# A change to a kernel

A Trainium2 kernel in raw Bass. Each change is traced through the code before it is run; then its result is given, and at the end why.

## The inputs

From the reference program:

~~~python
D_MODEL = 1024
BATCH = 1
SEQ = 512
DEPTH = 1
HEAD_DIM = 64
MIX_WIDTH = D_MODEL
ATTN_WIDTH = MIX_WIDTH // 2
FOURIER_WIDTH = MIX_WIDTH - ATTN_WIDTH
N_FOURIER_GROUPS = FOURIER_WIDTH // HEAD_DIM
N_Q_HEADS = ATTN_WIDTH // HEAD_DIM
Q_PER_KV = 4
N_KV_HEADS = N_Q_HEADS // Q_PER_KV
KV_WIDTH = N_KV_HEADS * HEAD_DIM
IN_PROJ_WIDTH = FOURIER_WIDTH + ATTN_WIDTH + 2 * KV_WIDTH
WINDOW = 128
BLOCK = 128
N_BUCKETS = 32
MAX_DISTANCE = 128
N_EXPERTS = 16
CAPACITY_FACTOR = 2
D_EXPERT = 1024
N_ADA = 6
EPS = 1e-6
DEPTH_2 = 2
BLOCK_Q = 128
NORM_EPS = 1e-6
MLA_HEADS = 8
MLA_Q_RANK = 256
MLA_KV_RANK = 128
MLA_NOPE = 64
MLA_ROPE = 32
MLA_V = 64
ROPE_BASE = 10000.0
DIFF_HEADS = 4
DIFF_QK = 64
DIFF_V = 2 * DIFF_QK
DIL_CONFIGS = ((128, 1), (512, 4), (2048, 16))
DIL_GROUPS = len(DIL_CONFIGS)
DIL_HEADS_PER_GROUP = 4
SB_HEADS = 4
D_FF = 2816
CONV_WIDTH = 3
EVEN_IN = sum(EVEN_SPLITS)
EVEN_OUT = MLA_HEADS * MLA_V + DIFF_HEADS * DIFF_V
SB_QKV = SB_HEADS * HEAD_DIM
def setup_inputs(seed=0):
    out = dict(first_inputs(seed))
    for name, value in second_inputs(seed + 1).items():
        if name != "x":
            out[name + "_2"] = value
    return out
def setup_inputs(seed=0):
    import zlib
    import numpy as np
    out = dict(_drawn_inputs(seed))
    spreads = {}
    factors = {'norm_mix_g': 8.0,
     'norm_ffn_g': 5.161,
     'b_fourier': 2.827,
     'q_norm_g': 8.0,
     'k_norm_g': 8.0,
     'sink': 8.0,
     'ev_cq_g_2': 6.716,
     'ev_ckv_g_2': 3.635,
     'ev_lam_k2_2': 34.176,
     'ffn_conv_b_2': 16.749,
     'ev_lam_q1_2': 8.0,
     'ev_lam_k1_2': 8.0,
     'ev_lam_q2_2': 5.296,
     'ev_subln_g_2': 8.0,
     'ev_post_g_2': 6.221,
     'od_pre_g_2': 5.303,
     'od_post_g_2': 6.708,
     'ffn_pre_g_2': 3.275,
     'ffn_post_g_2': 4.685}
    for name, (base, spread) in spreads.items():
        noise = np.random.default_rng([zlib.crc32(name.encode()), seed]).standard_normal(out[name].shape)
        drawn = base * np.exp(spread * noise) if base else spread * noise
        out[name] = __import__('jax').numpy.asarray(drawn.astype(out[name].dtype))
    for name, factor in factors.items():
        out[name] = (out[name] * factor).astype(out[name].dtype)
    return out
~~~

## The kernel

This version passes the check below. Parts that the changes do not touch are left out, as marked.

~~~python
import math
from contextlib import ExitStack
import numpy as np
import concourse.bass as bass
from concourse import mybir
F32 = mybir.dt.float32
F32R = mybir.dt.float32r
ALU = mybir.AluOpType
ACT = mybir.ActivationFunctionType
AX_X = mybir.AxisListType.X
P = 128
S = 512
TT = S // P
D = 1024
DT = D // P
HD = 64
EPS = 1e-6
NEG = -1e30
N_HEADS, KV_HEADS = 8, 2
# ... lines 20 to 35 left out
RING = 6
SLAB = 2048
# ... lines 38 to 48 left out
    at = {}
# ... lines 50 to 105 left out
    at, w = {}, 0
    for name, v in table.items():
        at[name] = (w, v.shape[1])
# ... lines 109 to 116 left out
def build(nc, t, out, CONST_AT):
    VEC = vec_columns()
    with ExitStack() as ctx:
# ... lines 120 to 122 left out
        def sem(name):
            if name not in sems:
                sems[name] = ctx.enter_context(nc.semaphore(name))
            return sems[name]
        def alias(name, shape, before=0, dtype=F32R):
            with ExitStack() as tmp:
                if before:
                    tmp.enter_context(nc.sbuf_tensor(f"{name}_before", [P, before], F32))
                return tmp.enter_context(nc.sbuf_tensor(name, shape, dtype))
# ... lines 132 to 135 left out
        xT = sb("xT", [P, DT, S])
        h_high = alias("h_high", [P, DT, S])
        hT = sb("hT", [P, DT, S])
        const = sb("const", [P, t["const"].shape[1]])
        vec = sb("vec", [P, len(VEC_GROUPS) * P])
        mod = sb("mod", [P, 48])
# ... lines 142 to 144 left out
        norm_area = alias("norm_area", [P, SLAB], dtype=F32)
        ff_split0 = alias("ff_split0", [P, 2, S])
        square = sb("square", [P, SQ, S])
        root = sb("root", [P, S])
        ff_split1 = alias("ff_split1", [P, 2, S])
        rstd = sb("rstd", [P, 2, S])
        normed = rstd
        WORK = 20000
        LOW_EV, LOW_OD, LOW_FF = 0, 2 * 6 * S + TT * 12 * HD + 4 * S + TT * SB_H * HD, (FT + 8) * S
        low_ev, low_od, low_ff = (alias(f"low_{n}", [P, DT, S], at) for n, at in (("ev", LOW_EV), ("od", LOW_OD), ("ff", LOW_FF)))
        MOE_AT = 7168 + 2 * DT * N_EXP + 3 * TT * N_EXP + N_EXP + TT + 8 + 3 * TT * P
# ... lines 156 to 161 stand in the diff
        bias_dram = nc.dram_tensor("bias_rows", (N_HEADS, BIAS_W), F32, kind="Internal").ap()
        def cst(name):
            a, w = CONST_AT[name]
# ... lines 165 to 167 left out
        assert CONST_AT["dil2"][0] + S == MASKS + SLAB
        ident, ones, head_ones = cst("ident"), cst("ones"), cst("head_ones")
        rel, causal = cst("rel"), cst("causal")
        ymix = hT
        def col(name, i=0):
            return vec[:, VEC[name] + i:VEC[name] + i + 1]
        class Area:
            def __init__(self, at=0):
                self.at = at
            def take(self, *shape):
                n = int(np.prod(shape))
                v = work[:, self.at:self.at + n]
                self.at += n
                assert self.at <= WORK, self.at
                if len(shape) == 1:
                    return v
                names = "abcd"[:len(shape)]
                return v.rearrange(f"p ({' '.join(names)}) -> p {' '.join(names)}",
                                   **{x: s for x, s in zip(names, shape)})
# ... lines 187 to 197 left out
        a = Area()
        x_tok = a.take(TT, D)
        vec_row = a.take(len(VEC_GROUPS), P)
        lam_b = a.take(4, HD)
# ... lines 202 to 207 stand in the diff
        k1 = a.take(S)
        v1 = a.take(TT, P)
        fold = a.take(2, 2, S)
# ... lines 211 to 220 stand in the diff
        s1 = Area(s_at).take(3, 2, 1 + 3 * P)
        a = Area()
        h_tok = a.take(TT, D)
        b = Area(a.at)
# ... lines 225 to 288 left out
        slabs = []
        MOE_N = 24 * PAIRS
        HIGH_SLOTS, TAIL_SLOTS, H_SLOTS = (RING, RING + 1), range(RING + 2, RING + 6), (RING + 6, RING + 7)
        CONST_SLOT, NORM_SLOT = RING + 8, RING + 9
        N_SLOTS = RING + 10
        EARLY = 6
        slot_loaded = [sem(f"slot{i}_loaded") for i in range(N_SLOTS)]
# ... lines 296 to 299 left out
        def slot_of(g):
            if g < EARLY:
                return (*TAIL_SLOTS, *HIGH_SLOTS)[g]
            if not moe_at or g < moe_at[0]:
                return (g - EARLY) % RING
            if g < moe_at[0] + MOE_N:
                return moe_slots[(g - moe_at[0]) % N_SLOTS]
            return late_slots[(g - moe_at[0] - MOE_N) % RING]
# ... lines 308 to 331 left out
        def viewed(words, shape):
            g = len(slabs)
            shape_of[g] = (words, shape)
            return shape(slab_view(g)[:, 0:words])
        def plan_cols(w, c0, n, used, count):
            kt = w.shape[0] // P
            v = viewed(kt * n, lambda x: x.rearrange("p (k n) -> p k n", k=kt))
            g = plan([(v, w[:, c0:c0 + n].rearrange("(k p) n -> p k n", p=P))], used, count)
            return g, v
        def plan_rows(w, k0, nk, used, count):
            n = w.shape[1]
            v = viewed(nk * n, lambda x: x.rearrange("p (k n) -> p k n", k=nk))
            g = plan([(v, w[k0 * P:(k0 + nk) * P, :].rearrange("(k p) n -> p k n", p=P))], used, count)
            return g, v
        def loaded(eng, g):
# ... lines 347 to 357 stand in the diff
            return len(split_slabs) - len(gvs)
        def high_of(n, words):
            return w_third[:, 0:words] if high_place[n] == 2 else w_high[:, high_place[n], 0:words]
        def halves(g):
            n = split_slabs.index(g)
            words, shape = shape_of[g]
            return shape(high_of(n, words)), shape(ring_low[:, slot_of(g), 0:words])
        def ready_pe(pe, g):
            if g in split_slabs:
                pe.wait_ge(sem("split_low"), split_slabs.index(g) + 1)
            else:
                loaded(pe, g)
        def split_act(act, n):
# ... lines 371 to 380 stand in the diff
            g = split_slabs[n]
            dve.wait_ge(sem("split_high"), n + 1)
            words = shape_of[g][0]
            dve.tensor_tensor(ring_low[:, slot_of(g), 0:words], slab_view(g)[:, 0:words], high_of(n, words).bitcast(F32),
                              ALU.subtract).then_inc(sem("split_low"), 1)
        w_ada = t["w_ada"][0]
        ada_w = []
        def plan_ada(c):
            for k in range(DT):
                v = slab_view(len(slabs))
                ada_w.append((plan([(v, w_ada[P * k:P * k + P, SLAB * c:SLAB * c + SLAB])], sem("ada_used"), len(ada_w) + 1), v))
        plan_ada(0)
        w_in = t["w_in"][0]
# ... lines 394 to 405 stand in the diff
            plan_ada(c)
        w_out = t["w_out"][0]
        out1_w = []
        for j in range(4):
            v = slab_view(len(slabs)).rearrange("p (k n) -> p k n", k=DT)
            cs = slice(256 * j, 256 * j + 256)
            pieces = [(v[:, 0:4, :], w_out[0:S, cs].rearrange("(k p) n -> p k n", p=P))]
            for b in range(2):
                r0 = S + 256 * b
                pieces.append((v[64 * b:64 * b + 64, 4:8, :],
                               w_out[r0:r0 + 256, cs].rearrange("(k p) n -> p k n", p=HD)))
            out1_w.append((plan(pieces, sem("out1_done"), 2 * (j + 1)), v))
        MOE_0 = len(slabs)
# ... lines 419 to 438 left out
        for m in range(MOE_N):
            v = slab_view(len(slabs)).rearrange("p (k n) -> p k n", k=2)
            moe_w.append((plan([(v, moe_source(m // 24, m % 24))], sem("moe_used"), m + 1), v))
        late_slots += sorted(range(RING), key=lambda n: slot_holds[n])
        high_free = [slot_holds[n] - MOE_0 + 1 for n in HIGH_SLOTS]
        ew = t["ev_w_in_2"][0]
        ev_cq = plan_cols(ew, 0, 256, sem("evin_done"), 2)
        ev_kv = plan_cols(ew, 256, 160, sem("evin_done"), 4)
        ev_dq = [plan_cols(ew, 416 + 256 * j, 256, sem("evin_done"), 4 + 2 * (j + 1)) for j in range(2)]
        ev_dk = [plan_cols(ew, 928 + 256 * j, 256, sem("evin_done"), 8 + 2 * (j + 1)) for j in range(2)]
        ev_dv = [plan_cols(ew, 1440 + 256 * j, 256, sem("evin_done"), 12 + TT * (j + 1)) for j in range(2)]
        ev_uq = plan_cols(t["ev_w_uq_2"][0], 0, 768, sem("mlaq_done"), MLA_H)
        ev_ukv = plan_cols(t["ev_w_ukv_2"][0], 0, 1024, sem("mlak_done"), MLA_H + TT)
        ev_out = [plan_cols(t["ev_w_out_2"][0], 256 * j, 256, sem("out2_done"), 2 * (j + 1)) for j in range(4)]
        def plan_ffn(i):
            up, down = [], []
            wu, wd = t["ffn_w_up_2"][i], t["ffn_w_down_2"][i]
            for j in range(FT):
# ... lines 457 to 459 left out
                up.append((plan(pieces, sem("up_done"), 2 * FT * i + 2 * (j + 1)), v))
            for j in range(FT // 2):
                down.append(plan_rows(wd, 2 * j, 2, sem("down_used"), FT * i + 2 * (j + 1)))
# ... lines 463 to 465 left out
        od_qk = [plan_cols(ow, 256 * j, 256, sem("odin_done"), 2 * (j + 1)) for j in range(6)]
        od_v = [plan_cols(ow, 1536 + 256 * j, 256, sem("odin_done"), 12 + TT * (j + 1)) for j in range(3)]
        od_sqk = [plan_cols(ow, 2304 + 256 * j, 256, sem("odin_done"), 24 + 2 * (j + 1)) for j in range(2)]
# ... lines 469 to 475 stand in the diff
        OD_SPLIT = split(OD_SLABS, third=2)
        UP_SPLIT[1], DOWN_SPLIT[1] = split(ffn_w[1][0], third=2), split(ffn_w[1][1])
        def half(v, i, n=HD):
            return v[n * (i % 2):n * (i % 2) + n]
        class Unit:
            def __init__(self, kind, segs, vals, out, pair, lead=0):
                self.kind, self.segs, self.vals, self.out, self.pair, self.lead = kind, segs, vals, out, pair, lead
                self.width = sum(w for _, w in segs)
# ... lines 484 to 522 left out
        class Attention:
# ... lines 524 to 541 left out
            def multiplied(self, u):
                return sem("att_pv"), self.first + u + 1
            def out(self, u):
# ... lines 545 to 547 left out
                return sem("att_out"), self.first - self.late0 + u + 1 - late
# ... lines 549 to 602 left out
        def attention_act(act, att):
            units, s = att.units, att.s
            n, u0 = len(units), att.first
            def exponents(u):
                act.wait_ge(sem("att_max"), u0 + u + 1)
                w = units[u].lead + units[u].width
                for r in range(2):
                    row = s[:, u % att.bufs, r, 0:w]
                    act.activation(row, row, ACT.Exp, bias=st_neg[:, u % 4, r:r + 1], accum_out=st_den[:, u % 4, r:r + 1])                       .then_inc(sem("att_exp"), 1)
            def turned(u):
                at = att.turned(u - 1)[1] if u else att.chunk0
                for c, (r, j0, m) in enumerate(units[u].chunks):
# ... lines 615 to 617 left out
                    act.activation(att.pt[u % 2][r][:, P * j0:P * (j0 + m)],
                                   bank[TURN_BANKS[(at + c - att.chunk0) % 2]][:, 0:P * m], ACT.Copy).then_inc(sem("att_pt"), 1)
            def out(u):
                o = bank[att.out_banks[u % len(att.out_banks)]]
                act.wait_ge(*att.multiplied(u))
                if units[u].kind == "late":
                    act.activation(spread_rec[:, u % 2, :], o[:, P:2 * P], ACT.Copy).then_inc(sem("att_spread"), 1)
                else:
                    act.activation(units[u].out, o[:, 0:P], ACT.Copy).then_inc(sem("att_out"), 1)
# ... lines 627 to 635 left out
        def attention_dve(dve, mark, att, before_unit=None):
# ... lines 637 to 640 left out
            for step in range(n + 3):
# ... lines 642 to 674 left out
                if 0 <= v < n and units[v].kind != "late":
# ... lines 676 to 678 left out
                    if x.kind == "minus":
# ... lines 680 to 682 left out
                        dve.scalar_tensor_tensor(p0, p1, rec[:, 1:2], p0, ALU.mult, ALU.add).then_inc(sem("att_probs"), 2)
# ... lines 684 to 692 left out
        BEFORE = {x[0]: tuple(sum(y[c] for y in NORMS[:i]) for c in range(1, 4)) for i, x in enumerate(NORMS)}
# ... lines 694 to 704 left out
        SUM_BANK, SPREAD_BANK = 6, 7
        def wide_step(name, what):
            (at,) = [e for e, steps in WIDE_STEPS.items() if what in steps[name]]
            steps = WIDE_STEPS[at]
            return sem(at), sum(len(steps[n]) for n in WIDE[:WIDE.index(name)]) + steps[name].index(what) + 1
# ... lines 710 to 712 left out
        def route_step(name):
            (at,) = [e for e, steps in ROUTE_STEPS.items() if name in steps]
            return sem(at), ROUTE_STEPS[at].index(name) + 1
        def scaled(name, n=1):
            return sem("norm_scaled"), BEFORE[name][2] + n
        X_TOKEN_BANK, OUT_TOKEN_BANK = ((7, 0), (1, 2)), ((3, 4), (5, 6))
        def added(name, k=DT):
            return sem("x_added"), DT * POST.index(name) + k
# ... lines 721 to 725 left out
        def rms_root(act, name, norms, n):
            act.wait_ge(sem("norm_summed"), BEFORE[name][0] + sum(len(x[0]) for x in norms[:n + 1]))
            if n >= 2:
                act.wait_ge(*scaled(name, n - 1))
            act.activation(rstd[:, n % 2, :], bank[6 + n % 2][:, :], ACT.Sqrt, scale=norms[n][2], bias=eps_col)\
               .then_inc(sem("norm_root"), 1)
        def rms_sum(pe, name, norms, n):
            s0, n0, _ = BEFORE[name]
            srcs, m, _ = norms[n]
# ... lines 735 to 748 left out
            e.then_inc(sem("norm_scaled"), 1)
        def wide_square(act, name, k, x):
            act.activation(squared(name, k), x, ACT.Square).then_inc(sem("wide_squared"), 1)
        def wide_part(act, name):
            act.wait_ge(*wide_step(name, "second"))
            act.activation(WIDE_PART, bank[SUM_BANK][:, :], ACT.Copy).then_inc(wide_step(name, "part")[0], 1)
        def wide_root(act, name):
            act.wait_ge(*wide_step(name, "sums"))
            act.activation(sqrt_col, bank[SUM_BANK][:, 0:TT], ACT.Sqrt, scale=1.0 / D, bias=eps_col)\
               .then_inc(wide_step(name, "root")[0], 1)
        def root_table(act):
            act.activation(idle_col, eps_col, ACT.Sqrt)
        def wide_keep(act, name):
            act.wait_ge(*wide_step(name, "spread"))
            act.activation(root[:, :], bank[SPREAD_BANK][:, :], ACT.Copy).then_inc(wide_step(name, "kept")[0], 1)
        def wide_sum(pe, name, ks):
            pe.wait_ge(sem("wide_squared"), DT * WIDE.index(name) + ks[-1] + 1)
# ... lines 766 to 769 left out
            mm.then_inc(wide_step(name, "first" if ks[0] == 0 else "second")[0], 1)
# ... lines 771 to 773 left out
        def token_sums(pe, name, last):
# ... lines 775 to 778 left out
            if last:
                pe.wait_ge(sem("wide_squared"), DT * WIDE.index(name) + DT)
# ... lines 781 to 784 left out
        def wide_inverse(dve, name):
            dve.wait_ge(*wide_step(name, "root"))
            dve.reciprocal(inverse_col, sqrt_col).then_inc(sem("wide_inverse"), 1)
        def inverted(name):
            return sem("wide_inverse"), WIDE.index(name) + 1
        def wide_spread(pe, name):
            pe.wait_ge(*inverted(name))
            for i in range(TT):
                mm = pe.matmul(bank[SPREAD_BANK][:, P * i:P * i + P], inverse_col[:, i:i + 1].to_broadcast([P, P]), ident, start=True,
                               stop=True)
            mm.then_inc(wide_step(name, "spread")[0], 1)
# ... lines 796 to 802 stand in the diff
            dve.wait_ge(*wide_step(name, "spread"))
            t0 = DT * POST.index(name)
            for k in range(DT + 1):
                if k < DT:
                    if k >= 2:
                        dve.wait_ge(*added(name, k - 1))
                    dve.scalar_tensor_tensor(normed[:, k % 2, :], src[:, k, :], gain(k), bank[SPREAD_BANK][:, :], ALU.mult, ALU.mult)\
# ... lines 810 to 814 left out
        def gained(name, k):
            return sem("x_gained"), DT * LATE.index(name) + k
        def gain_x_act(act, name, ready, gain, third, behind=0):
            root_table(act)
            for k in range(DT + behind):
                if k < DT:
                    act.wait_ge(*ready(k))
                    act.activation(h_high[:, k, :], xT[:, k, :], ACT.Copy, scale=gain(k)).then_inc(sem("x_gained"), 1)
# ... lines 823 to 835 left out
        def start_late_pe(pe, step, name, tiles, early, sums):
# ... lines 837 to 846 left out
            for k in range(DT):
                pe.wait_ge(*gained(name, k + 1))
                for i, (g, st, mv, m, w) in enumerate(tiles):
                    if k == 0:
                        pe.wait_ge(sem("split_high"), split_slabs.index(g) + 1)
# ... lines 852 to 857 left out
            for k in range(DT):
                pe.wait_ge(sem("x_low"), DT * LATE.index(name) + k + 1)
# ... lines 860 to 885 left out
        QK_AT = 2 * TT
        NORM_QK = [([x], head_ones, 1.0 / HD) for x in q1_tiles + [k1]]
        NORM_C = [([cq[:, 0, :], cq[:, 1, :]], ones, 1.0 / 256), ([ckv], ones, 1.0 / 128)]
        NORM_SUB = [([ymix[:, 4 + h, :]], ones, 1.0 / DIFF_V) for h in range(DIFF_H)]
        def project_pe(pe, name, banks, tiles, ready=None, within=None, after=None, started=0, skip=0):
            for i, (g, st, mv, m, w) in enumerate(tiles):
                if i < skip:
                    continue
                ready_pe(pe, g)
                if i >= len(banks):
                    pe.wait_ge(sem(f"{name}_copied"), i - len(banks) + 1)
                for kt in range(started if i < len(banks) else 0, len(st)):
                    if ready and i == 0:
                        pe.wait_ge(*ready(kt))
                    mm = pe.matmul(bank[banks[i % len(banks)]][0:m, 0:w], st[kt], mv[kt], start=(kt == 0),
                                   stop=(kt == len(st) - 1))
                    if within and i == len(tiles) - 1 and 2 * (kt + 1) == len(st):
                        within()
                mm.then_inc(sem(f"{name}_done"), 1)
                if after:
                    after(i)
        def start_pe(pe, banks, tiles, kts, after=None):
            for i, b in enumerate(banks):
                g, st, mv, m, w = tiles[i]
# ... lines 910 to 914 left out
        def features(gv, src, c0, n=P):
            g, v = gv
            kt = v.shape[1]
            return (g, [v[:, k, c0:c0 + n] for k in range(kt)], [src[:, k, :] for k in range(kt)], n, S)
        def tokens(gv, src, i, c0, n):
            g, v = gv
            kt = v.shape[1]
            return (g, [src[:, k, P * i:P * i + P] for k in range(kt)], [v[:, k, c0:c0 + n] for k in range(kt)], P, n)
        def three(w_hi, w_lo, x_hi, x_lo):
            return [(w_hi, x_hi), (w_lo, x_hi), (w_hi, x_lo)]
        def split_features(g, low, pick, kt=DT):
            hi, lo = halves(g)
            p = [x for k in range(kt) for x in three(pick(hi, k), pick(lo, k), h_high[:, k, :], low[:, k, :])]
            return (g, [x[0] for x in p], [x[1] for x in p], pick(hi, 0).shape[-1], S)
        def split_columns(gv, low, c0, n=P):
            return split_features(gv[0], low, lambda v, k: v[:, k, c0:c0 + n])
        def split_tokens(gv, low, i, c0, n):
            hi, lo = halves(gv[0])
            t = slice(P * i, P * i + P)
            p = [x for k in range(DT) for x in three(hi[:, k, c0:c0 + n], lo[:, k, c0:c0 + n], h_high[:, k, t], low[:, k, t])]
            return (gv[0], [x[1] for x in p], [x[0] for x in p], P, n)
        def copy_out(eng, name, i, nb, o, m, w, scale=1.0):
# ... lines 937 to 948 stand in the diff
        evin_out = ([(cq[:, 0, :], P, S), (cq[:, 1, :], P, S), (ckv, P, S), (kr[0:96], 96, S)]
                    + [(dq[:, h, :], P, S) for h in range(4)] + [(dk[:, h, :], P, S) for h in range(4)]
                    + [(dv[:, i, 256 * j:256 * j + 256], P, 256) for j in range(2) for i in range(TT)])
        odin_tiles = ([split_columns(gv, low_od, P * c) for gv in od_qk for c in range(2)]
                      + [split_tokens(gv, low_od, i, 0, 256) for gv in od_v for i in range(TT)]
                      + [split_columns(gv, low_od, P * c) for gv in od_sqk for c in range(2)]
                      + [split_tokens(od_sv, low_od, i, 0, 256) for i in range(TT)])
# ... lines 956 to 987 left out
        def sb_log_act(act, h):
# ... lines 989 to 997 left out
            act.activation(t, t, ACT.Ln, bias=1.0).then_inc(sem("sb_log"), 1)
# ... lines 999 to 1001 left out
        def sb_out_act(act, h):
            act.wait_ge(sem("sb_pv"), h + 1)
            act.activation(half(ymix, h)[:, 2 + h // 2, :], bank[4][0:HD, :], ACT.Copy).then_inc(sem("sb_out"), 1)
# ... lines 1005 to 1035 left out
        def ff_high_act(act, i, k):
# ... lines 1037 to 1039 left out
            act.activation(ff_half(k)[0], ff[:, k, :], ACT.Copy).then_inc(sem("ff_high"), 1)
        def ff_low_dve(dve, i, k):
            dve.wait_ge(sem("ff_high"), FT * i + k + 1)
            dve.tensor_tensor(ff_half(k)[1], ff[:, k, :], ff_half(k)[0].bitcast(F32), ALU.subtract).then_inc(sem("ff_low"), 1)
# ... lines 1044 to 1056 left out
        def _(sp):
            sp.dma_start(const[:, 0:FIRST], t["const"][:, 0:FIRST]).then_inc(sem("const_loaded"), 16)
            def load(g):
                pieces, _, _ = slabs[g]
                if before_in_slot[g] is not None:
                    _, used, count = slabs[before_in_slot[g]]
                    sp.wait_ge(used, count)
                for o, i in pieces:
                    sp.dma_start(o, i).then_inc(slot_loaded[slot_of(g)], 16)
            sp.dma_start(x_tok, t["x"][0].rearrange("(i p) d -> p i d", p=P)).then_inc(sem("x_loaded"), 16)
            for g in range(0, DT + 2):
                load(g)
            for c0, c1 in ((FIRST, MASKS), (MASKS + SLAB, t["const"].shape[1])):
                sp.dma_start(const[:, c0:c1], t["const"][:, c0:c1]).then_inc(sem("tables_loaded"), 16)
# ... lines 1071 to 1076 stand in the diff
                    sp.wait_ge(sem("out1_done"), DT)
                if before_in_slot[g] is None and slot_of(g) == NORM_SLOT:
                    sp.wait_ge(*wide_step("ffn", "sums"))
                load(g)
            for g in range(MOE_0 + MOE_N, len(slabs)):
                load(g)
                if g == MOE_0 + MOE_N + RING - 1:
                    sp.wait_ge(sem("moe_used"), slot_holds[CONST_SLOT] - MOE_0 + 1)
                    sp.dma_start(const[:, MASKS:MASKS + SLAB], t["const"][:, MASKS:MASKS + SLAB]).then_inc(sem("tables_loaded"), 16)
            for i in range(TT):
                for j in range(2):
                    sp.wait_ge(sem("y_ready"), 2 * i + j + 1)
                    sp.dma_start(out[0][P * i:P * i + P, S * j:S * j + S], x_tok[:, i, S * j:S * j + S]).then_inc(sem("y_stored"), 16)
            sp.wait_ge(sem("y_stored"), 16 * 2 * TT)
        @block.gpsimd
        def _(pool):
# ... lines 1093 to 1096 left out
            pool.dma_start(sink_b, t["sink"].to_broadcast([P, N_HEADS])).then_inc(sem("gain_loaded"), 16)
            for i, name in enumerate(("ev_lam_q1_2", "ev_lam_k1_2", "ev_lam_q2_2", "ev_lam_k2_2")):
                pool.dma_start(lam_b[:, i, :], t[name].to_broadcast([P, HD])).then_inc(sem("lam_loaded"), 16)
            pool.wait_ge(sem("ada_used"), len(TAIL_SLOTS))
# ... lines 1101 to 1104 left out
                .then_inc(sem("wf_loaded"), 16)
# ... lines 1106 to 1115 left out
        def _(pe):
            pe.wait_ge(sem("const_loaded"), 16)
            def turn_vec(g):
                n = sum(x[1] for x in VEC_GROUPS[g])
                pe.transpose(bank[1 + g][:, 0:n], vec_row[0:n, g, :], ident[0:n, 0:n]).then_inc(sem("vec_turned"), 1)
# ... lines 1121 to 1134 left out
            def ada_slab(m):
# ... lines 1136 to 1141 left out
                mm.then_inc(sem("ada_used"), 1)
            def ada_turn(part):
                pe.wait_ge(sem("ada_row"), 2 * (part + 1))
                for q in range(TT):
                    mm = pe.transpose(bank[ADA_BANK[part]][:, P * q:P * q + 98], mod_row[0:98, part, P * q:P * q + P],
                                      ident[0:98, 0:98])
                mm.then_inc(sem("ada_turned"), 1)
            for m in range(DT):
# ... lines 1150 to 1152 left out
                if m == 1:
                    pe.wait_ge(sem("late_vec_loaded"), 16 * sum(len(g) for g in VEC_GROUPS[1:]))
                    pe.wait_ge(sem("x_copied"), DT)
                    for g in range(1, len(VEC_GROUPS)):
# ... lines 1157 to 1163 stand in the diff
                    pe.matmul(bank[5][0:N_HEADS, :], relb[0:N_BUCKETS + 1, :], cst("bucket")[0:N_BUCKETS + 1, :], start=True,
# ... lines 1165 to 1171 stand in the diff
                    pe.wait_ge(sem("bias_copied"), h - 1)
                pe.matmul(bank[4 + h % 2][:, 0:3 * P], cst("flip"), bias_up[:, h, :], start=True, stop=True)\
                  .then_inc(sem("bias_flipped"), 1)
            pe.wait_ge(sem("bias_copied"), N_HEADS)
            pe.wait_ge(sem("wf_loaded"), 16)
            pe.wait_ge(sem("in1_copied"), len(in1_tiles))
# ... lines 1178 to 1184 left out
            for f in range(TT):
                for odd in range(2):
                    i = 2 * f + odd
                    if i >= 4:
                        pe.wait_ge(sem("dft_copied"), i - 3)
                    for k in range(2):
                        mm = pe.matmul(bank[i % 4][:, 0:2 * DFT_W], fold[:, odd, k, P * f:P * f + P], v[:, k, odd], start=(k == 0),
# ... lines 1192 to 1197 stand in the diff
                    pe.wait_ge(sem("dft_copied"), 4 * f + 6 if f == 0 else 2 * TT)
                if f >= 2:
                    pe.wait_ge(sem("four_copied"), f - 1)
                for c in range(2):
                    mm = pe.matmul(bank[2 * (f % 2) + c][:, 0:SEQ_W], chan_w[:, c, f, :], seq_dft[:, c, f, :], start=True, stop=True)
# ... lines 1203 to 1208 stand in the diff
                pe.wait_ge(sem("out1_copied"), k + 1)
                if k >= 2:
                    pe.wait_ge(sem("htok_copied"), k - 1)
                for i in range(TT):
                    mm = pe.transpose(bank[4 + k % 2][:, P * i:P * i + P], xT[:, k, P * i:P * i + P], ident)
# ... lines 1214 to 1291 left out
            def gate_up_pe(i, e, w):
# ... lines 1293 to 1301 left out
                mm.then_inc(sem("moe_used"), 1)
# ... lines 1303 to 1307 left out
            def down_pe(i, e, w):
# ... lines 1309 to 1315 left out
                mm.then_inc(sem("moe_used"), 1)
# ... lines 1317 to 1400 left out
            project_pe(pe, "out2", [0, 1, 2, 3], out2_tiles, started=4, ready=lambda k: scaled("sub", k - 3),
                       within=lambda: wide_sum(pe, "evpost", range(4, 7)),
                       after=lambda i: wide_sum(pe, "evpost", range(4)) if i == 4 else None)
# ... lines 1404 to 1469 left out
            project_pe(pe, "out3", [0, 1, 2, 3], out3_tiles, started=2, within=lambda: wide_sum(pe, "odpost", range(4, 7)),
                       after=lambda i: wide_sum(pe, "odpost", range(4)) if i == 4 else None)
# ... lines 1472 to 1483 left out
            for i in range(2):
                turn_tokens(xT, i, X_TOKEN_BANK[i]).then_inc(sem("x_last_turned"), 1)
            token_sums(pe, "fpost1", True)
            pe.wait_ge(sem("down_copied"), 2 * DT)
            for i in range(TT):
                if i == 1:
                    pe.wait_ge(*wide_step("fpost1", "root"))
# ... lines 1491 to 1493 left out
                if i + 2 < TT:
                    pe.wait_ge(sem("x_last_copied"), 2 * (i + 1))
                    turn_tokens(xT, i + 2, X_TOKEN_BANK[i]).then_inc(sem("x_last_turned"), 1)
        @block.scalar
        def _(act):
# ... lines 1499 to 1504 left out
            def copy_vec(g):
                n = sum(x[1] for x in VEC_GROUPS[g])
                act.wait_ge(sem("vec_turned"), g + 1)
                act.activation(vec[:, P * g:P * g + n], bank[1 + g][:, 0:n], ACT.Copy).then_inc(sem("vec_copied"), 1)
# ... lines 1509 to 1517 left out
            def ada_rows(part):
                if part:
                    act.wait_ge(sem("pool_cleared"), 3)
                act.wait_ge(sem("ada_used"), 3 * DT if part else DT)
                for j in range(2):
                    rows = slice(32 * j, 32 * j + 1 + part)
                    r = act.activation(mod_row[rows, part, :], bank[ADA_BANK[part]][rows, :], ACT.Copy)
                r.then_inc(sem("ada_row"), 1)
# ... lines 1526 to 1540 stand in the diff
                    act.dma_start(bias_dram, bias_row[0:N_HEADS]).then_inc(sem("bias_stored"), 16)
# ... lines 1542 to 1549 stand in the diff
            act.wait_ge(sem("pool_cleared"), 1)
            act.wait_ge(sem("chan_done"), 1)
            for c in range(2):
                w = bank[4 + c][0:HD, :].rearrange("p (f b d) -> p f b d", b=2, d=HD)
                for b in range(2):
                    act.activation(chan_w[HD * b:HD * b + HD, c, :, HD * b:HD * b + HD], w[:, :, b, :], ACT.Copy)\
                       .then_inc(sem("chan_copied"), 1)
            for i in range(2 * TT):
                f, odd = divmod(i, 2)
# ... lines 1559 to 1564 stand in the diff
                    act.wait_ge(sem("four_copied"), f - 1)
                act.activation(four_a[:, f % 2, :], bank[2 * (f % 2)][:, 0:SEQ_W], ACT.Identity, bias=col("b_fourier", f))\
                   .then_inc(sem("four_even"), 1)
            attention_act(act, WIN_A)
            ada_rows(1)
            def copy_h(k):
                act.wait_ge(sem("htok_turned"), k + 1)
                act.activation(h_tok[:, :, P * k:P * k + P], bank[4 + k % 2][:, :].rearrange("p (i d) -> p i d", i=TT), ACT.Copy)\
# ... lines 1573 to 1579 left out
            act.activation(shift_row, bank[7][:, 0:N_EXP], ACT.Copy).then_inc(route_step("shift_copied")[0], 1)
# ... lines 1581 to 1594 left out
            act.activation(aff_T[0:N_EXP, :], bank[5][0:N_EXP, :], ACT.Copy).then_inc(route_step("affT_copied")[0], 1)
            def rows_act(i, j):
                act.wait_ge(sem("gathered"), 2 * i + j + 1)
                act.activation(x_rows[:, S * j:S * j + S], bank[GATHER_BANK[j]][:, :], ACT.Copy).then_inc(sem("xrow_copied"), 1)
            def gathered_act(i, j):
                act.wait_ge(sem("x_turned_e"), 2 * i + j + 1)
                for k in range(4 * j, 4 * j + 4):
                    act.activation(x_in[:, k, :], bank[X_BANK[j]][:, P * (k % 4):P * (k % 4) + P], ACT.Identity,
                                   scale=gain2[:, k:k + 1], bias=mod[:, 24 + k:25 + k]).then_inc(sem("xin_copied"), 1)
            def pick_act(i):
                act.wait_ge(sem("pick_turned"), i + 1)
                act.activation(pick[:, :], bank[6][:, :], ACT.Copy).then_inc(sem("pick_copied"), 1)
            def silu_expert_act(i, e):
                act.wait_ge(sem("moe_used"), i * (2 * E_SLABS) + 8 * (e + 1))
# ... lines 1609 to 1613 left out
            def y_act(i, e):
                act.wait_ge(sem("moe_used"), i * (2 * E_SLABS) + 16 + 4 * (e + 1))
# ... lines 1616 to 1650 left out
            for h in range(MLA_H):
                act.wait_ge(sem("mlaq_done"), h + 1)
                act.activation(q_mla[0:96, h, :], bank[h % 2][0:96, :], ACT.Copy).then_inc(sem("mlaq_copied"), 1)
            for h in range(MLA_H):
                act.wait_ge(sem("mlak_done"), h + 1)
                act.activation(k_mla[0:NOPE, h, :], bank[h % 4][0:NOPE, :], ACT.Copy).then_inc(sem("mlak_copied"), 1)
            for i in range(TT):
                act.wait_ge(sem("mlak_done"), MLA_H + i + 1)
                act.activation(v_mla[:, i, :], bank[(MLA_H + i) % 4][:, :], ACT.Copy).then_inc(sem("mlak_copied"), 1)
# ... lines 1660 to 1727 left out
        def _(dve):
# ... lines 1729 to 1739 left out
            for k in range(DT):
                dve.wait_ge(sem("x_turned"), k + 1)
                dve.tensor_copy(xT[:, k, :], bank[2 + k % 4][:, :]).then_inc(sem("x_copied"), 1)
# ... lines 1743 to 1745 left out
            def ada_rows_dve(part):
# ... lines 1747 to 1750 left out
                dve.wait_ge(sem("ada_used"), 3 * DT if part else DT)
# ... lines 1752 to 1755 left out
            def ada_columns(part):
                dve.wait_ge(sem("ada_turned"), part + 1)
                turned = bank[ADA_BANK[part]][:, :].rearrange("p (q j r) -> p j q r", q=TT, j=TT)
                for c in ((0,), (1, 2))[part]:
                    link(dve.tensor_tensor(mod_v[:, c], turned[:, :, :, c - part], b_v[:, c], ALU.add))
            def ada_gain(o, scale, g):
                link(dve.scalar_tensor_tensor(o[:, :], mod[:, scale:scale + DT], 1.0, vec[:, VEC[g]:VEC[g] + DT], ALU.add, ALU.mult))
            wide_inverse(dve, "mix")
            dve.wait_ge(*inverted("mix"))
            ada_rows_dve(0)
            dve.wait_ge(sem("vec_copied"), 1)
# ... lines 1767 to 1772 stand in the diff
            dve.wait_ge(sem("lam_exp"), 1)
            link(dve.tensor_tensor(lam_t[:, 4:5], lam_t[:, 3:4], lam_t[:, 2:3], ALU.subtract))
# ... lines 1775 to 1786 stand in the diff
                b = bank[2 * (f % 2) + 1]
                dve.tensor_tensor(ymix[:, f, 0:HALF + 1], four_a[:, f % 2, 0:HALF + 1], b[:, 0:HALF + 1], ALU.add)
                dve.tensor_tensor(ymix[:, f, S - 1:HALF:-1], four_a[:, f % 2, 1:HALF], b[:, 1:HALF], ALU.subtract)\
                   .then_inc(sem("four_copied"), 1)
            dve.wait_ge(sem("bias_copied"), N_HEADS)
# ... lines 1792 to 1794 left out
            for k in range(DT):
                dve.wait_ge(sem("out1_done"), k + 1)
                dve.scalar_tensor_tensor(xT[:, k, :], bank[k % 4][:, :], mod[:, 16 + k:17 + k], xT[:, k, :], ALU.mult,
                                         ALU.add).then_inc(sem("out1_copied"), 1)
# ... lines 1799 to 1829 left out
            dve.tensor_scalar(rank[0:N_EXP, :], rank[0:N_EXP, :], -1.0, None, ALU.add).then_inc(route_step("rank_ready")[0], 1)
# ... lines 1831 to 1856 left out
            def scattered_dve(i, k, banks):
                dve.wait_ge(sem("scatter_done"), i * DT + (k + 1))
                dve.scalar_tensor_tensor(xT[:, k, :], bank[banks[k % len(banks)]][:, :], mod[:, 40 + k:41 + k], xT[:, k, :],
                                         ALU.mult, ALU.add).then_inc(sem("scattered"), 1)
# ... lines 1861 to 1903 left out
            for h in range(MLA_H):
# ... lines 1905 to 1907 left out
                dve.tensor_tensor(q_mla[R, h, :], tmp_a[R, :], tmp_b[R, :], ALU.add).then_inc(sem("mlaq_roped"), 1)
# ... lines 1909 to 1928 left out
            def ffn_dve(i):
# ... lines 1930 to 1933 left out
                for j in range(FT):
# ... lines 1935 to 1945 left out
                    for b in range(2):
# ... lines 1947 to 1953 left out
                        dve.scalar_tensor_tensor(y[:, 2:S], u[:, 0:S - 2], vec[:, cw + f:cw + f + 1], y[:, 2:S],
                                                 ALU.mult, ALU.add).then_inc(sem("up_conv"), 1)
# ... lines 1956 to 1960 left out
                for n, m in enumerate(DOWN_ORDER):
                    gain = 1.0 if i == 0 else col("ffn_post_g_2", DT + m)
                    dve.wait_ge(sem("wide_squared"), DT * WIDE.index(f"fpost{i}") + n + 1)
                    dve.tensor_scalar(out_ff[:, m, :], bank[m][:, :], gain, None, ALU.mult).then_inc(sem("down_copied"), 1)
# ... lines 1965 to 2034 left out
~~~

## The check

Each version is built for the chip and then run in the instruction-level simulator with its race detector on. The run must end, and the outputs must be finite and agree with the reference within bounds. A version can fail by a data race, a semaphore race, a deadlock, NaN or inf, wrong values, a read of memory that it has not written, or a refusal by the build. The simulator fills memory that was never written with NaN and refuses most reads of bytes that still belong to an earlier tile.

## Change 1, to the kernel above

~~~diff
--- before.py
+++ after.py
@@ -156,6 +156,8 @@
         pick = alias("pick", [P, S], MOE_AT)
         y_high, y_low = (alias(f"y_{n}", [P, D], MOE_AT + S + at) for n, at in (("high", 0), ("low", D)))
         MOE_END = MOE_AT + S + 2 * D
+        IN_AT = WORK - 4 * SLAB
+        low_in = alias("low_in", [P, DT, S], IN_AT)
         w_third = alias("w_third", [P, SLAB], 4 * SLAB)
         work = sb("work", [P, WORK])
         bank = [ctx.enter_context(nc.psum_tensor(f"bank{i}", [P, S], F32)) for i in range(8)]
@@ -202,6 +204,7 @@
         lam_p = a.take(2, HD)
         mod_row = a.take(ADA_C, S)
         ADA_BANK = [0, 6]
+        h_in = Area(IN_AT).take(DT, S)
         a = Area()
         u_tok = a.take(TT, S)
         q1 = a.take(TT, S)
@@ -211,10 +214,11 @@
         seq_dft = a.take(2, TT, SEQ_W)
         four_a = a.take(2, SEQ_W)
         chan_w = a.take(2, TT, P)
-        bias1 = a.take(N_HEADS, 3 * P)
         wf = a.take(8 * HD)
         relb = a.take(N_HEADS)
         bias_row = a.take(BIAS_W)
+        assert a.at <= IN_AT
+        bias1 = a.take(N_HEADS, 3 * P)
         pt1 = a.take(2, 2, 3 * P)
         s_at = a.at
         bias_up = a.take(N_HEADS, 3 * P)
@@ -347,11 +351,19 @@
             eng.wait_ge(slot_loaded[slot_of(g)], loaded_at[g])
         split_slabs = []
         high_place, high_before, high_holder = [], [], {}
-        def split(gvs, third=None):
+        def split(gvs, third=None, first=None):
             for i, (g, _) in enumerate(gvs):
                 n = len(split_slabs)
-                place = 2 if i == third else n % 2
-                high_before.append(high_holder.get(place))
+                if first and i < 2:
+                    place = i
+                elif i == third:
+                    place = 2
+                else:
+                    place = 1 - [x for x in high_place if x < 2][-1]
+                if first and i < 2:
+                    high_before.append(first[i])
+                else:
+                    high_before.append(slabs[high_holder[place]][1:] if place in high_holder else None)
                 high_holder[place] = g
                 high_place.append(place)
                 split_slabs.append(g)
@@ -371,10 +383,7 @@
             g = split_slabs[n]
             loaded(act, g)
             if high_before[n] is not None:
-                _, used, count = slabs[high_before[n]]
-                act.wait_ge(used, count)
-            elif n < 2:
-                act.wait_ge(sem("moe_used"), high_free[n])
+                act.wait_ge(*high_before[n])
             words = shape_of[g][0]
             act.activation(high_of(n, words), slab_view(g)[:, 0:words], ACT.Copy).then_inc(sem("split_high"), 1)
         def split_dve(dve, n):
@@ -394,12 +403,13 @@
         in_u = [plan_cols(w_in, 256 * j, 256, sem("in1_done"), TT * (j + 1)) for j in range(2)]
         in_q = []
         for j in range(2):
+            viewed(SLAB, lambda x: x.rearrange("p (k r n) -> p k r n", k=DT, r=2))
             v = slab_view(len(slabs)).rearrange("p (k r b c) -> p k r b c", k=DT, r=2, b=2)
             pieces = [(v[:, :, r, b, :], w_in[:, S + 256 * b + 128 * j + HD * r:S + 256 * b + 128 * j + HD * r + HD]
                        .rearrange("(k p) n -> p k n", p=P)) for r in range(2) for b in range(2)]
             in_q.append((plan(pieces, sem("in1_done"), 2 * TT + 2 * (j + 1)),
                          v.rearrange("p k r b c -> p k r (b c)")))
-        in_kv = plan_cols(w_in, 1024, 256, sem("in1_done"), 2 * TT + 4 + 1 + TT)
+        in_kv = plan_cols(w_in, 1024, 256, sem("in1_done"), 2 * TT + 4 + 2)
         v = slab_view(len(slabs))[:, 0:8 * DFT_W].rearrange("p (k o c n) -> p k o c n", k=2, o=2, c=2)
         dft_w = (plan([(v, t["dft"].rearrange("(k p) o c n -> p k o c n", p=P))], sem("dft_done"), 2 * TT), v)
         for c in range(1, ADA_C):
@@ -469,7 +479,8 @@
         od_sv = plan_cols(ow, 2816, 256, sem("odin_done"), 28 + TT)
         od_out = [plan_cols(t["od_w_out_2"][0], 512 * j, 512, sem("out3_done"), 4 * (j + 1)) for j in range(2)]
         ffn_w.append(plan_ffn(1))
-        EV_SPLIT = split([ev_cq, ev_kv] + ev_dq + ev_dk + ev_dv, third=2)
+        IN_SPLIT = split(in_u + in_q + [in_kv], first=[(sem("ada_used"), EARLY - 1 + i) for i in range(2)])
+        EV_SPLIT = split([ev_cq, ev_kv] + ev_dq + ev_dk + ev_dv, third=2, first=[(sem("moe_used"), n) for n in high_free])
         UP_SPLIT, DOWN_SPLIT = [0, 0], [0, 0]
         UP_SPLIT[0], DOWN_SPLIT[0] = split(ffn_w[0][0], third=2), split(ffn_w[0][1])
         OD_SLABS = od_qk + od_v + od_sqk + [od_sv]
@@ -796,7 +807,7 @@
         def wide_scale(dve, name, gain):
             dve.wait_ge(*wide_step(name, "spread"))
             for k in range(DT):
-                dve.scalar_tensor_tensor(hT[:, k, :], xT[:, k, :], gain(k), bank[SPREAD_BANK][:, :], ALU.mult, ALU.mult)\
+                dve.scalar_tensor_tensor(h_in[:, k, :], xT[:, k, :], gain(k), bank[SPREAD_BANK][:, :], ALU.mult, ALU.mult)\
                    .then_inc(sem("norm_scaled"), 1)
         def add_normed_dve(dve, name, src, gain):
             wide_inverse(dve, name)
@@ -937,12 +948,11 @@
             eng.wait_ge(sem(f"{name}_done"), i + 1)
             src = bank[i % nb][0:m, 0:w]
             eng.activation(o, src, ACT.Copy, scale=scale).then_inc(sem(f"{name}_copied"), 1)
-        in1_tiles = ([tokens(in_u[j], hT, i, 0, 256) for j in range(2) for i in range(TT)]
-                     + [(g, [v[:, k, r, :] for k in range(DT)], [hT[:, k, :] for k in range(DT)], P, S)
-                        for g, v in in_q for r in range(2)]
-                     + [features(in_kv, hT, 0)] + [tokens(in_kv, hT, i, P, P) for i in range(TT)])
+        in1_tiles = ([split_tokens(in_u[j], low_in, i, 0, 256) for j in range(2) for i in range(TT)]
+                     + [split_features(g, low_in, lambda v, k, r=r: v[:, k, r, :]) for g, _ in in_q for r in range(2)]
+                     + [split_columns(in_kv, low_in, 0), split_columns(in_kv, low_in, P)])
         in1_out = ([(u_tok[:, i, 256 * j:256 * j + 256], P, 256) for j in range(2) for i in range(TT)]
-                   + [(q1[:, i, :], P, S) for i in range(4)] + [(k1, P, S)] + [(v1[:, i, :], P, P) for i in range(TT)])
+                   + [(q1[:, i, :], P, S) for i in range(4)] + [(k1, P, S), (root[:, :], P, S)])
         evin_tiles = ([split_columns(ev_cq, low_ev, 0), split_columns(ev_cq, low_ev, P), split_columns(ev_kv, low_ev, 0), split_columns(ev_kv, low_ev, 64, 96)]
                       + [split_columns(gv, low_ev, P * c) for gv in ev_dq + ev_dk for c in range(2)]
                       + [split_tokens(gv, low_ev, i, 0, 256) for gv in ev_dv for i in range(TT)])
@@ -1071,6 +1081,8 @@
             for g in range(DT + 2, MOE_0):
                 load(g)
             for g in range(MOE_0, MOE_0 + MOE_N):
+                if g - MOE_0 < N_SLOTS and slot_of(g) in HIGH_SLOTS:
+                    sp.wait_ge(sem("in1_done"), len(in1_tiles))
                 if g - MOE_0 < N_SLOTS and slot_of(g) == TAIL_SLOTS[0]:
                     sp.wait_ge(*WIN_A.out(len(win_units) - 1))
                 if before_in_slot[g] is None and slot_of(g) == H_SLOTS[0]:
@@ -1157,7 +1169,7 @@
                         turn_vec(g)
             ada_turn(0)
             def in1_after(i):
-                if i == 1:
+                if i == 4:
                     pe.wait_ge(sem("tables_loaded"), 32)
                     pe.wait_ge(sem("relb_loaded"), 16)
                     pe.wait_ge(sem("pool_cleared"), 2)
@@ -1165,7 +1177,24 @@
                               stop=True).then_inc(sem("bias_sum"), 1)
                 if QK_AT < i <= QK_AT + len(NORM_QK):
                     rms_sum(pe, "qk", NORM_QK, i - QK_AT - 1)
-            project_pe(pe, "in1", [0, 1, 2, 3], in1_tiles, ready=lambda k: (sem("h1_ready"), k + 1), after=in1_after)
+            begun = in1_tiles[0:4]
+            for k in range(DT):
+                pe.wait_ge(sem("h1_ready"), k + 1)
+                if k == 0:
+                    pe.wait_ge(sem("split_high"), IN_SPLIT + 1)
+                for i, (_, st, mv, m, w) in enumerate(begun):
+                    pe.matmul(bank[i][0:m, 0:w], st[3 * k], mv[3 * k], start=(k == 0), stop=False)
+            pe.wait_ge(sem("split_low"), IN_SPLIT + 1)
+            for k in range(DT):
+                for i, (_, st, mv, m, w) in enumerate(begun):
+                    pe.matmul(bank[i][0:m, 0:w], st[3 * k + 1], mv[3 * k + 1], start=False, stop=False)
+            for k in range(DT):
+                pe.wait_ge(sem("h1_low"), k + 1)
+                for i, (_, st, mv, m, w) in enumerate(begun):
+                    mm = pe.matmul(bank[i][0:m, 0:w], st[3 * k + 2], mv[3 * k + 2], start=False, stop=(k == DT - 1))
+                    if k == DT - 1:
+                        mm.then_inc(sem("in1_done"), 1)
+            project_pe(pe, "in1", [0, 1, 2, 3], in1_tiles, after=in1_after, skip=4)
             pe.wait_ge(sem("bias_loaded"), 16 * N_HEADS)
             for h in range(N_HEADS):
                 if h >= 2:
@@ -1192,6 +1221,9 @@
                                        stop=(k == 1))
                     mm.then_inc(sem("dft_done"), 1)
             pe.wait_ge(sem("chan_copied"), 4)
+            for i in range(TT):
+                mm = pe.transpose(bank[4][:, P * i:P * i + P], root[:, P * i:P * i + P], ident)
+            mm.then_inc(sem("v_turned"), 1)
             for f in range(TT):
                 pe.wait_ge(sem("dft_copied"), 2 * (f + 1))
                 if f < 2:
@@ -1203,6 +1235,7 @@
                 mm.then_inc(sem("four_done"), 1)
             pe.wait_ge(sem("four_copied"), TT)
             pe.wait_ge(*scaled("qk", 5))
+            pe.wait_ge(sem("v_turned"), 2)
             attention_pe(pe, WIN_A, lambda u: ada_slab(DT + u))
             pe.wait_ge(*WIN_A.out(len(win_units) - 1))
             def turn_x(k):
@@ -1526,15 +1559,19 @@
             for g in range(1, len(VEC_GROUPS)):
                 copy_vec(g)
             ada_rows(0)
+            split_act(act, IN_SPLIT)
             for k in range(DT):
                 act.wait_ge(*scaled("mix", k + 1))
-                act.activation(hT[:, k, :], hT[:, k, :], ACT.Identity, bias=mod[:, k:k + 1]).then_inc(sem("h1_ready"), 1)
+                act.activation(h_high[:, k, :], h_in[:, k, :], ACT.Identity, bias=mod[:, k:k + 1]).then_inc(sem("h1_ready"), 1)
+            split_act(act, IN_SPLIT + 1)
             act.wait_ge(sem("lam_dots"), 1)
             act.activation(lam_t[:, 2:4], lam_t[:, 0:2], ACT.Exp).then_inc(sem("lam_exp"), 1)
             act.wait_ge(sem("lam_used"), 1)
             for i, (o, m, w) in enumerate(in1_out):
                 copy_out(act, "in1", i, 4, o, m, w)
-                if i == 1:
+                if i in (3, 7, 9):
+                    split_act(act, IN_SPLIT + (3, 7, 9).index(i) + 2)
+                if i == 4:
                     act.wait_ge(sem("bias_sum"), 1)
                     act.activation(bias_row[0:N_HEADS, :], bank[5][0:N_HEADS, :], ACT.Copy).then_inc(sem("bias_row"), 1)
                     act.wait_ge(sem("bias_row"), 1)
@@ -1542,8 +1579,9 @@
                 if QK_AT <= i < QK_AT + len(NORM_QK):
                     act.wait_ge(sem("in1_copied"), i + 1)
                     rms_square(act, "qk", NORM_QK, i - QK_AT, 0)
-                if QK_AT + 2 <= i < QK_AT + 2 + len(NORM_QK):
+                if QK_AT + 2 <= i:
                     rms_root(act, "qk", NORM_QK, i - QK_AT - 2)
+            rms_root(act, "qk", NORM_QK, len(NORM_QK) - 1)
             for h in range(N_HEADS):
                 act.wait_ge(sem("bias_flipped"), h + 1)
                 act.activation(bias1[:, h, :], bank[4 + h % 2][:, 0:3 * P], ACT.Copy).then_inc(sem("bias_copied"), 1)
@@ -1559,6 +1597,8 @@
                 act.wait_ge(sem("dft_done"), i + 1)
                 act.activation(seq_dft[:, :, f, odd:HALF + 2:2], bank[i % 4][:, 0:2 * DFT_W].rearrange("p (c n) -> p c n", c=2),
                                ACT.Copy).then_inc(sem("dft_copied"), 1)
+            act.wait_ge(sem("v_turned"), 1)
+            act.activation(v1[:, :, :].rearrange("p i n -> p (i n)"), bank[4][:, :], ACT.Copy).then_inc(sem("v_turned"), 1)
             for f in range(TT):
                 act.wait_ge(sem("four_done"), f + 1)
                 if f >= 2:
@@ -1767,6 +1807,12 @@
             ada_columns(0)
             ada_gain(gain1, DT, "norm_mix_g")
             wide_scale(dve, "mix", lambda k: gain1[:, k:k + 1])
+            split_dve(dve, IN_SPLIT)
+            for k in range(DT):
+                dve.wait_ge(sem("h1_ready"), k + 1)
+                dve.scalar_tensor_tensor(low_in[:, k, :], h_in[:, k, :], mod[:, k:k + 1], h_high[:, k, :].bitcast(F32), ALU.add,
+                                         ALU.subtract).then_inc(sem("h1_low"), 1)
+            split_dve(dve, IN_SPLIT + 1)
             dve.wait_ge(sem("lam_loaded"), 64)
             link(dve.tensor_tensor(lam_p, lam_b[:, 0::2, :], lam_b[:, 1::2, :], ALU.mult))
             dve.reduce_sum(lam_t[:, 0:2], lam_p, AX_X).then_inc(sem("lam_dots"), 1)
@@ -1775,12 +1821,15 @@
             dve.tensor_scalar(neg_lam, lam_t[:, 4:5], -LAM_INIT, None, ALU.add).then_inc(sem("lam_used"), 1)
             dve.wait_ge(sem("gain_loaded"), 96)
             link(dve.tensor_scalar(subln_g, subln_g, 1.0 - LAM_INIT, None, ALU.mult))
+            split_dve(dve, IN_SPLIT + 2)
             for k in range(2):
                 dve.wait_ge(sem("in1_copied"), 2 * TT)
                 dve.tensor_tensor(fold[:, 0, k, :], u_tok[:, k, :], u_tok[:, k + 2, :], ALU.add)
                 dve.tensor_tensor(fold[:, 1, k, :], u_tok[:, k, :], u_tok[:, k + 2, :], ALU.subtract).then_inc(sem("folded"), 1)
             for n in range(5):
                 x = (q1_tiles + [k1])[n]
+                if n < 2:
+                    split_dve(dve, IN_SPLIT + 3 + n)
                 rms_dve(dve, "qk", n, [(x, x, qg_col if n < 4 else kg_col)])
             for f in range(TT):
                 dve.wait_ge(sem("four_even"), f + 1)
~~~

### Trace

1. The hunks, in order.
- `IN_AT = 20000 - 8192 = 11808`; `low_in` aliases work words 11808..15903.
- `h_in` is the same words through `work`.
- `bias1` moves behind `wf`, `relb`, `bias_row`; assert on `a.at`.
- `split` gains `first`, a new place rule and stored waits; `split_act` uses them.
- `in_q` registers a shape; `in_kv` count becomes 14.
- `IN_SPLIT` of five slabs precedes `EV_SPLIT`.
- `wide_scale` writes `h_in`.
- `in1_tiles` and `in1_out` become 14 entries; V goes transposed into `root`.
- SP waits `in1_done` 14 before the HIGH slots.
- PE: bias sum at i == 4, hand-written first four tiles, V transposes into bank 4, wait `v_turned` 2.
- ACT: splits, `h_high`, late `rms_root`, copy to `v1`.
- DVE: splits and `low_in`.

2. Slots. `plan_ada(0)` takes g 0..7: g 0..3 TAIL, 4 and 5 HIGH, 6 and 7 ring 0 and 1. Then `in_u` is g 8, 9 (slots 2, 3), `in_q` 10, 11 (slots 4, 5), `in_kv` 12 (slot 0), dft 13 (slot 1). All five split slabs have `slot_of` below 6, so `ring_low[:, slot_of(g)]` is in range.

3. Does the first high copy overwrite ada weights still in use? `first` gives `ada_used` 5 and 6 (`EARLY - 1 + i`). Slab 4 is consumed at count 5, slab 5 at 6. Closed, if places 0 and 1 are the HIGH slots in order, as `high_free` already assumes.

4. Places: 0, 1, then `1 - last`: 0, 1, 0. `slabs[...][1:]` is `(used, count)`, since slabs unpack as three. Waits for n+2, n+3, n+4 are `in1_done` 4, 8, 10. PE reads of the old high half end at those counts, and DVE's read of it preceded `split_low`, which PE awaited. Closed.

5. Later places. EV now goes 0, 1, 2, 0, 1, 0, 1, 0. Entry 3 waits on entry 0 and entry 4 on entry 1; the old rule had 3 on 1 and 4 on 0. Each awaited slab is no later than one already awaited by then. UP starts 1, 0, 2: the first three remain distinct. The EV `first` waits equal the old `high_free` ones, and entry 2 has no holder, as before. Closed on the printed lines; the later callers are left out.

6. Space of the moved buffers. `u_tok` 2048, `q1` 4096, `k1` 4608, `v1` 5120, `fold` 7168. The slice `odd:HALF + 2:2` and DFT output suggest 258 for SEQ_W with HALF 256: `seq_dft` 9232, `four_a` 9748, `chan_w` 10772, `wf` 11284, `relb` 11292, `bias_row` (512, as bank 5 is copied whole) 11804. The assert against 11808 holds by four words; SEQ_W itself is defined in a left-out line. `bias1` is then 11804..14875, `pt1` to 16411, `bias_up` from 16412: the last two are where they were.

7. Do these overlap live data? `h_in` lies in the first two TAIL slots; `ada_rows_dve(0)` waits `ada_used` 8 before `wide_scale`. `bias1` overwrites `low_in`, but ACT writes it after `bias_flipped`, an increment on a PE matmul behind all in1 matmuls, and the Trainium skill's TensorE page states that matmuls start and complete in program order. `bias_up` starts above 15904, so its DMA may overlap in1 freely. `wf` at 10772 is above the early area, about 4096 + vec rows + 384 + 1536. Closed.

8. Precision and type. `alias` defaults to F32R, and `h_high` is bitcast to F32 wherever DVE reads it. If `work` rounded like F32R, the low part would be lost. The aliases exist precisely to give an F32R name over `sb` storage, and `norm_area` asks for F32 explicitly; the definition of `sb` is left out. `h_in` then keeps full precision.

9. In-place `low_in`: `(h_in + mod) - h_high` at the same address per element. DVE waits `h1_ready` k+1; ACT has by then read `h_in` and written `h_high`, and had itself waited `scaled("mix", k+1)`. This covers DVE's own read after write too. `h_high` equals `h_in + mod` rounded, so the sum is right.

10. First four tiles. `split_tokens` lists per k: (w_hi, x_hi), (w_lo, x_hi), (w_hi, x_lo). Indices 3k, 3k+1, 3k+2 match the waits `split_high`, `split_low`, `h1_low`. Start is at k = 0 only, stop at k = 7 of the third pass; each tile has its own bank 0..3. The four groups are open together in different banks, so no `first_mm` clears another. Bank 0's ada data was read by DVE before `h1_ready`. `in1_done` reaches 4.

11. `project_pe` with skip 4: tile 4 needs `split_low` IN+2 and `in1_copied` 1. ACT's order is split +0, eight `h1_ready`, split +1, lam, copies. DVE's order is low +0, eight lows, low +1, lam, low +2. Nothing there waits on tile 4.

12. Cycle at the later splits? ACT i = 3 copies, then split +2 (`in1_done` 4, already met); DVE +2; PE tile 8 follows. ACT i = 7 gives +3; DVE folds after `in1_copied` 8 and then +3 before `rms_dve` 0; tile 10 runs. ACT i = 9 gives +4 after `in1_done` 10. Root 0 comes at ACT i = 10, needing only tile 10 and the sum after tile 9. DVE then does +4; tile 12 runs. Root 2 at i = 12 needs `scaled` 1, from `rms_dve` 0. No cycle.

13. Sums: `8 < i <= 13` gives n = 0..4, with k1 at tile 12 summed after tile 13. Roots at i = 10..13 give n = 0..3 and the extra call gives 4, needing `scaled` 3. All five occur once.

14. Bias sum at i = 4 on PE matches ACT's i == 4; it uses bank 5, outside banks 0..3. ACT reaches it after copying tile 4, so it does not hold up that tile.

15. Ring counts: 4, 8, 10, 12, 14 equal the tiles finished. The weight's low half sits in the ring slot; SP reloads after these counts, behind PE's reads.

16. V: `split_columns(in_kv, low_in, P)` gives 128 features by 512 tokens in `root`. PE has waited `in1_copied` 14 before transposing. Each 128-column transpose gives tokens by features, as `v1[:, i, :]` needs. Bank 4 is free after `chan_copied` 4. Does another writer touch `root` meanwhile? `wide_keep` is for later norms, and NORM_SLOT's load waits for the ffn sums.

17. `v_turned` has PE and ACT increments. ACT increments only after its wait for 1, so only PE can meet 1; value 2 needs both. PE waits 2 before attention, covering `v1` and bank 4. ACT's position, after the dft copies and before the four loop, agrees with PE's order.

18. SP: HIGH slots are reloaded after `in1_done` 14; every slab in1 needs is below MOE_0 and loaded earlier. No cycle. `in_q` shape: k = 8, r = 2, n = 128 matches b·c = 128, and `r=r` binds the lambda.

19. Weighing: no fault follows from the printed lines. The riskiest access is `bias1` and `low_in` sharing words, closed by `bias_flipped` behind in1 on PE; next is the four-word margin of the assert. Left-out callers of the shifted split indices keep some doubt. The forecast is a pass.

Verdict before the run: it passes the check (chance of passing: 80 in 100).

### Result

The version passed the check. It also gave the right result on a Trainium2 chip.

## Why change 1 passed

A near version failed with a data race:

~~~text
RaceCondition: Single-core race (core 0)
WRITE(work) without proper synchronization with prior op WRITE(work) that updates wf_loaded to 16, but this WRITE only waited on wf_loaded >= 0. The prior op is SDMA packets on SWDGE queue 0 (qPoolDynamic) engines 0,1,2,3,4,5,6,7,8,9,10,11,12,13,14,15 (#10 on engine 0).
Prior Instruction I-778 :  PL DMACopy out=[dt.float32@work_set+13844:[[20000, 64], [64, 8], [1, 64]]] in=[dt.float32@in_w_fourier_set:[[64, 64], [4096, 8], [1, 64]]] queue=qPoolDynamic mode=Copy oob_is_err=True cce_op=AluOpType.bypass single_packet=False ant_dge_precooked=False  update:S[wf_loaded]+=16
[cut]
~~~

From that version to this one:

~~~diff
--- before.py
+++ after.py
@@ -215,8 +215,9 @@
         four_a = a.take(2, SEQ_W)
         chan_w = a.take(2, TT, P)
-        bias1 = a.take(N_HEADS, 3 * P)
         wf = a.take(8 * HD)
         relb = a.take(N_HEADS)
         bias_row = a.take(BIAS_W)
+        assert a.at <= IN_AT
+        bias1 = a.take(N_HEADS, 3 * P)
         pt1 = a.take(2, 2, 3 * P)
         s_at = a.at
@@ -354,5 +355,10 @@
             for i, (g, _) in enumerate(gvs):
                 n = len(split_slabs)
-                place = 2 if i == third else i % 2
+                if first and i < 2:
+                    place = i
+                elif i == third:
+                    place = 2
+                else:
+                    place = 1 - [x for x in high_place if x < 2][-1]
                 if first and i < 2:
                     high_before.append(first[i])
@@ -1558,7 +1564,7 @@
                 act.wait_ge(*scaled("mix", k + 1))
                 act.activation(h_high[:, k, :], h_in[:, k, :], ACT.Identity, bias=mod[:, k:k + 1]).then_inc(sem("h1_ready"), 1)
+            split_act(act, IN_SPLIT + 1)
             act.wait_ge(sem("lam_dots"), 1)
             act.activation(lam_t[:, 2:4], lam_t[:, 0:2], ACT.Exp).then_inc(sem("lam_exp"), 1)
-            split_act(act, IN_SPLIT + 1)
             act.wait_ge(sem("lam_used"), 1)
             for i, (o, m, w) in enumerate(in1_out):
~~~

The tight place is the strip of `work` words 11808 to 15903, which `h_in` and `low_in` share. `wide_scale` fills it on DVE with no printed wait on `wf_loaded`, while the Pool queue may load `wf` independently. In this version `wf`, `relb` and `bias_row` come before `bias1`, and `assert a.at <= IN_AT` keeps them out: `wf` takes words 10772 to 11283 and the last word of `bias_row` is 11803.

The near version put the 3072 words of `bias1` first. Its message shows the `wf` load at `work_set+13844`, which is 10772 + 3072, inside the strip. The other WRITE is not named; likely it is `wide_scale` writing `h_in` at k = 3 or 4, since `wf` covers strip words 2036 to 2547. `bias1` may cross the strip, because it is written only after `bias_flipped`, behind every in1 matmul.

The near version also had ACT wait for `lam_dots` before `split_act(act, IN_SPLIT + 1)`, while DVE reaches `lam_dots` only after `split_dve(dve, IN_SPLIT + 1)`, which waits for that split. By the code this is a cycle; no run shows it, as the race was reported. Here the split comes first. The third difference, the place rule in `split`, gives the five in1 slabs the places 0, 1, 0, 1, 0 in both versions, so it does not bear on this race.

The rule, that an unordered load must not share bytes with the norm output, comes from the code and the message.

The trace in hindsight. Step 6 decided it: its layout puts `wf`, `relb` and `bias_row` below 11808, and the near message's 13844 minus 3072 confirms its 10772, which had rested on a guessed SEQ_W of 258. Step 11 lists the ACT and DVE orders that avoid the `lam_dots` cycle. The weakness is that step 7 compared `wf` only with the early area and never asked what orders its load against `wide_scale`; step 19 then ranked `bias1` first and the four-word margin second. Step 8 rested on the left-out `sb` and step 5 on left-out callers; the pass settles both for the check, and the chip run gave the right result.

To carry over. When a change lays a new buffer over words of a shared work area, list each DMA-loaded tile by address against it and find the wait that orders the load with the new writer; where none exists, check that the addresses are disjoint.
